# A change to a kernel

A Trainium2 kernel in raw Bass. Each change is traced through the code before it is run; then its result is given, and at the end why.

## The inputs

From the reference program:

~~~python
D_MODEL = 1024
BATCH = 1
SEQ = 1024
DEPTH = 2
DEC_BATCH = 8
DEC_SEQ = 1
PAST_LEN = 1024
PAGE_SIZE = 128
N_MIXERS = 2
N_ATTN_LAYERS = (DEPTH + N_MIXERS - 1) // N_MIXERS
N_RET_LAYERS = DEPTH // N_MIXERS
ATTN_HEAD_DIM = 64
ATTN_HEADS = D_MODEL // ATTN_HEAD_DIM
ATTN_KV_HEADS = 4
WINDOW = 128
ROPE_THETA = 10000.0
RET_KEY_DIM = 256
RET_HEADS = D_MODEL // RET_KEY_DIM
RET_VALUE_DIM = 2 * RET_KEY_DIM
RET_CHUNK = 128
D_FF = 256 * ((8 * D_MODEL // 3 + 255) // 256)
CONV_WIDTH = 3
LN_EPS = 1e-5
GN_EPS = 1e-5
DEEPNORM_ALPHA = (2.0 * DEPTH) ** 0.25
DEEPNORM_BETA = (8.0 * DEPTH) ** -0.25
kernel_name = 'swa_sink_retention_convffn_step'
_drawn_inputs = setup_inputs
def setup_inputs(seed: int = 0) -> dict:
    key = jax.random.key(seed)
    ks = jax.random.split(key, 20)
    def nrm(k, shape, scale):
        return jax.random.normal(k, shape, jnp.float32) * scale
    qkv_dim = (ATTN_HEADS + 2 * ATTN_KV_HEADS) * ATTN_HEAD_DIM
    ret_in_dim = 2 * RET_HEADS * RET_KEY_DIM + 2 * RET_HEADS * RET_VALUE_DIM
    return {
        'x_prompt': nrm(ks[0], (BATCH, SEQ, D_MODEL), 1.0),
        'x_sample': nrm(ks[1], (DEC_BATCH, DEC_SEQ, D_MODEL), 1.0),
        'cache_k_win': nrm(ks[2], (N_ATTN_LAYERS, DEC_BATCH, WINDOW, ATTN_KV_HEADS, ATTN_HEAD_DIM), 1.0),
        'cache_v_win': nrm(ks[3], (N_ATTN_LAYERS, DEC_BATCH, WINDOW, ATTN_KV_HEADS, ATTN_HEAD_DIM), 1.0),
        'state_ret': nrm(ks[4], (N_RET_LAYERS, DEC_BATCH, RET_HEADS, RET_KEY_DIM, RET_VALUE_DIM), 0.1),
        'state_conv': nrm(ks[5], (DEPTH, DEC_BATCH, CONV_WIDTH - 1, D_FF), 1.0),
        'attn_w_qkv': nrm(ks[6], (N_ATTN_LAYERS, D_MODEL, qkv_dim), D_MODEL ** -0.5),
        'attn_sinks': nrm(ks[7], (N_ATTN_LAYERS, ATTN_HEADS), 0.5),
        'attn_w_o': nrm(ks[8], (N_ATTN_LAYERS, ATTN_HEADS * ATTN_HEAD_DIM, D_MODEL), DEEPNORM_BETA * (ATTN_HEADS * ATTN_HEAD_DIM) ** -0.5),
        'ret_w_in': nrm(ks[9], (N_RET_LAYERS, D_MODEL, ret_in_dim), D_MODEL ** -0.5),
        'ret_w_o': nrm(ks[10], (N_RET_LAYERS, RET_HEADS * RET_VALUE_DIM, D_MODEL), DEEPNORM_BETA * (RET_HEADS * RET_VALUE_DIM) ** -0.5),
        'ffn_w_in': nrm(ks[11], (DEPTH, D_MODEL, 2 * D_FF), D_MODEL ** -0.5),
        'ffn_conv_w': nrm(ks[12], (DEPTH, CONV_WIDTH, D_FF), CONV_WIDTH ** -0.5),
        'ffn_conv_b': nrm(ks[13], (DEPTH, D_FF), 0.02),
        'ffn_w_out': nrm(ks[14], (DEPTH, D_FF, D_MODEL), DEEPNORM_BETA * D_FF ** -0.5),
        'ln_mix_g': 1.0 + nrm(ks[15], (DEPTH, D_MODEL), 0.02),
        'ln_mix_b': nrm(ks[16], (DEPTH, D_MODEL), 0.02),
        'ln_ffn_g': 1.0 + nrm(ks[17], (DEPTH, D_MODEL), 0.02),
        'ln_ffn_b': nrm(ks[18], (DEPTH, D_MODEL), 0.02),
    }
def setup_inputs(seed=0):
    import zlib
    import numpy as np
    out = dict(_drawn_inputs(seed))
    spreads = {}
    factors = {'attn_sinks': 46.471, 'ffn_conv_b': 8.0}
    for name, (base, spread) in spreads.items():
        noise = np.random.default_rng([zlib.crc32(name.encode()), seed]).standard_normal(out[name].shape)
        drawn = base * np.exp(spread * noise) if base else spread * noise
        out[name] = __import__('jax').numpy.asarray(drawn.astype(out[name].dtype))
    for name, factor in factors.items():
        out[name] = (out[name] * factor).astype(out[name].dtype)
    return out
~~~

## The kernel

This version passes the check below. Parts that the changes do not touch are left out, as marked.

~~~python
import math
import numpy as np
import concourse.bass as bass
from concourse import mybir
from contextlib import ExitStack
F32 = mybir.dt.float32
F32R = mybir.dt.float32r
ALU = mybir.AluOpType
ACT = mybir.ActivationFunctionType
AXX = mybir.AxisListType.X
P = 128
D = 1024
# ... lines 13 to 16 left out
NCH = 3
# ... lines 18 to 23 left out
RH = 4
# ... lines 25 to 38 left out
NI = RH * NB
# ... lines 40 to 56 left out
def columns(c):
    return slice(c * CH, (c + 1) * CH)
# ... lines 59 to 75 left out
    for ch in range(NCH):
# ... lines 77 to 82 left out
    for ch in range(NCH):
# ... lines 84 to 100 left out
LAST_USE = [max(head_jobs().index(KT * ch + ft) for ch in range(NCH) for ft in (2 * j, 2 * j + 1)) for j in range(4)]
def job_order():
# ... lines 103 to 111 left out
    jobs += [("p", RH - 1, j, ch) for j, ch in last_head_jobs()]
    jobs += [("o", h, q) for h in range(RH - 1) for q in head_jobs()]
# ... lines 114 to 117 left out
def unit_table():
# ... lines 119 to 156 left out
    for i, j in enumerate(LAST_ROWS):
        whole(n + i, (0, 2, 3, 1)[i % 4] if i < 8 else i - 8, J["p", RH - 1, j, NCH - 1])
    n += NT
    s_o = n
    for h in range(RH):
        for j in range(4):
            whole(n + j, j, J["o", h, head_jobs()[LAST_USE[j]]] if h < RH - 1 else J["o3", 0, 2 * KT + 2 * j + 1])
# ... lines 164 to 171 left out
    for _, half, pos, end in UNITS:
# ... lines 173 to 197 left out
def ret_slab(h, j):
    return S_R + BATCH_ROWS.index(j) if h == 0 else S_R + 2 * END_T[RET] + LAST_ROWS.index(j)
# ... lines 200 to 213 left out
FFN_SEMS = {
    "hb0": ("S", "x_in0", 16), "hb1": ("S", "x_in1", 16), "hb2": ("S", "x_in2", 16), "hs_in0": ("S", "x_in3", 16),
    "hs_in1": ("T", "turn_in", 32), "hp0": ("T", "cache_in", 32 * NG), "hp1": ("T", "table_in", 80),
    "xt_raw": ("T", "small", 3 * NB * NG), "xt_hi": ("T", "small2", NB * NG), "xt_lo": ("T", "inv", NB * NG),
# ... lines 218 to 220 left out
    "rt_silu": ("T", "shifted", GH * NB * NG), "back_hi": ("T", "v_in", NB * NG), "back_lo": ("T", "back", (NB + 1) * NG),
# ... lines 222 to 258 left out
def bank_table():
    bank, before, held = {}, {}, {}
    for n, key in enumerate(JOBS):
# ... lines 262 to 277 left out
        elif kind == "p":
            b = 2 + BATCH_ROWS.index(key[2]) if key[1] == 0 else (J[key] - J["p", RH - 1, 4, 0]) % 3
# ... lines 280 to 284 left out
        before[key] = held.get(b)
# ... lines 286 to 290 left out
    h, pair, ch = PAIRS[n]
# ... lines 292 to 296 left out
def fillers():
    out = []
    jobs = [("p", RH - 1, j, ch) for j, ch in last_head_jobs()][LEAD:]
# ... lines 300 to 302 left out
    jobs = [("o", h, q) for h in range(RH - 1) for q in head_jobs()]
# ... lines 304 to 310 left out
FILL = fillers()
def split_plan():
    first = {}
    for key in JOBS:
        if key[0] == "p" and key[1] == RH - 1:
            first.setdefault(S_R + 2 * END_T[RET] + LAST_ROWS.index(key[2]), J[key])
        if key[0] in ("o", "o3"):
            first.setdefault(S_O + 4 * (key[1] if key[0] == "o" else RH - 1) + key[2] % KT // 2, J[key])
    plan, done = {}, U_R + 2 * BATCH + 7 * PAIRS_RET
    for i in range(NI):
        for k in range(1, 5):
            if FILL[i][k]:
                job = J[FILL[i][k][-1]]
                due = sum(d <= job for d in DUE[:U_F1])
                need = sum(first.get(slab, 0) <= job + 4 for slab, _, _, _ in UNITS[:U_F1])
                done = max(done, min(due, max(done + 1, need)))
            plan[i, k] = done
    return plan
PLAN = split_plan()
def planned_slabs(i, k):
    return UNITS[PLAN[i, k] - 1][0] + 1
SAMPLES_BACK = (11, 19, 27, 33)
SAMPLES_PUT = (17, 19, 27, 33)
HEADS_SPLIT = (15, 16, 17, 19, 20, 21, 24, 26, 27, 31, 32, 33)
SEMS = ("w_mean raw_in0 raw_in1 raw_in2 hi_done lo_pool lo_done jobs x_in0 x_in1 x_in2 x_in3 c_in e_in g_in x_hi x_lo yadd "
        "n_sum n_acc n_mean n_half n_cent n_sq n_sum2 n_var n_std n_inv n_scaled n_dx n_px n_x n_hi n_lo y_out "
        "f_in border a_in conv keep silu gate f_out w_sum "
        "p_in prod rot plain out_r0 out_r1 out_p0 out_p1").split()
ATT_SEMS = ("table_in turn_in cache_in rope_t v_in v_fp qk back t_hi t_lo score shifted small small2 expd "
# ... lines 340 to 346 stand in the diff
    return slice(ch * CH, min((ch + 1) * CH, SEQ))
def sample_place(h):
    return slice(4 * h % KT, 4 * h % KT + 4), slice(SEQ, TOK)
SAMPLE_FREE = (("p", RH - 1, 11, NCH - 1), ("p", RH - 1, 11, NCH - 1), ("o", 0, 23), ("o", 1, 23))
def after(eng, sem, value):
    if value > 0:
        eng.wait_ge(sem, value)
def ln_bank(u):
    return (3, 4) if u == 0 else (6, 7)
LAST_SPLIT = (3, 5)
SUM_TILES = 6
def last_columns(half):
    part = slice(half * CH // 2, (half + 1) * CH // 2)
    return slice(2 * CH + part.start, 2 * CH + part.stop), part
def att_before(g, q):
    same = [r for r in range(q) if att_bank(g, r) == att_bank(g, q)]
    return same[-1] if same else None
def own_first(b):
    return b > 0 and b % KR == 0
# ... lines 366 to 369 left out
def build(nc, A):
    ctx = ExitStack()
    with ctx:
# ... lines 373 to 376 left out
        K.R = {n: ctx.enter_context(nc.semaphore("r_" + n)) for n in RET_SEMS}
# ... lines 378 to 393 left out
        K.xh = sb("xh", [P, KT, TOK], F32R)
        K.xl = sb("xl", [P, KT, TOK], F32R)
# ... lines 396 to 490 left out
        K.ob = sb("r_ob", [P, 4, W])
        K.ga = sb("r_ga", [P, RV])
# ... lines 493 to 545 left out
def unit_source(K, n):
    slab, half, _, _ = UNITS[n]
    part = slice(0, SLAB) if half is None else slice(half * HALF, half * HALF + HALF)
    return K.raw[:, slab % RAW, part]
def unit_hi_lo(K, n):
    _, half, pos, _ = UNITS[n]
    if pos >= 12:
        return K.zh[:, (pos - 12) // 2, :], K.zl[:, (pos - 12) // 2, :]
    part = slice(0, SLAB) if half is None else slice(pos % 2 * HALF, pos % 2 * HALF + HALF)
    return K.wh[:, pos // 2, part], K.wl[:, pos // 2, part]
def x_operand(K, sub, n, k):
    q1, q2, q = (slice(at + sub * TQ, at + (sub + 1) * TQ) for at in (0, TH, 0))
    return ((K.xh[:, k, q1], K.xl[:, k, q1]), (K.xh[:, 4 + k, q1], K.xl[:, 4 + k, q1]), (K.t1h[:, k, q], K.t1l[:, k, q]),
            (K.t2h[:, 0, k, q], K.t2l[:, 0, k, q]), (K.t2h[:, 1, k, q], K.t2l[:, 1, k, q]),
            (K.xh[:, 4 + k, q2], K.xl[:, 4 + k, q2]), (K.xh[:, k, q2], K.xl[:, k, q2]))[n]
def x_sum_place(K, n):
    return ((K.t1h[:, :, :], K.t1l[:, :, :], K.t1r[:, :, :]), (K.t2h[:, 0, :, :], K.t2l[:, 0, :, :], K.t2r[:, 0, :, :]),
            (K.t2h[:, 1, :, :], K.t2l[:, 1, :, :], K.t2r[:, 1, :, :]),
            (K.xh[:, 0:4, TH:TOK], K.xl[:, 0:4, TH:TOK], K.xr[:, :, TH:TOK]))[n]
def turn_places(K, r):
    return (K.turn_a[:, 0, :], K.turn_a[:, 1, :]) if r % 2 == 0 else (K.turn_a[:, 2, :], K.turn_b[:, :])
def quarter(r):
    sub, late = r // 2 % 2, r % 2
    at = late * TH + sub * TQ
    return late, sub, slice(at, at + TQ)
# ... lines 571 to 582 left out
def tensor_engine(pe, K):
    S, T, R, bank = K.S, K.T, K.R, K.bank
    wh, wl, xh, xl, ident = K.wh, K.wl, K.xh, K.xl, K.ident
    def tile(s, k):
        hi, lo = unit_hi_lo(K, UNIT_OF_SLAB[s])
        kk = slice(k * P, (k + 1) * P)
# ... lines 589 to 593 left out
    def up_job(key, s, ch):
        free(key)
        c = columns(ch)
        accumulate(pe, bank[BANK[key]][:, 0:CH], [(*tile(s, k), xh[:, k, c], xl[:, k, c]) for k in range(KT)])\
            .then_inc(S["jobs"], 1)
    def up_half(key, s, ch, half):
# ... lines 600 to 602 left out
        for k in range(4 * half, 4 * half + 4):
            ah, al = tile(s, k)
            pe.matmul(out, ah, xh[:, k, c], start=(k == 0), stop=False)
            pe.matmul(out, ah, xl[:, k, c], start=False, stop=False)
            mm = pe.matmul(out, al, xh[:, k, c], start=False, stop=(k == KT - 1))
# ... lines 608 to 632 left out
    def attention(g):
# ... lines 634 to 638 left out
        def project(b):
# ... lines 640 to 651 left out
            t = slice(b * W, b * W + m)
            terms = []
            for k in range(KT):
                kk = slice(k * P, (k + 1) * P)
                terms.append((xh[:, k, t], xl[:, k, t], wh[:, 0:3, kk], wl[:, 0:3, kk]))
            accumulate(pe, o, terms).then_inc(S["jobs"], 1)
        def turn(b):
# ... lines 659 to 671 left out
            t.then_inc(T["back"], 1)
        def scores(b):
# ... lines 674 to 680 left out
            for j in range(2):
                q = slice(W * j, W * j + W)
                passes = ((K.a_qh, K.a_kh), (K.a_qh, K.a_kl), (K.a_ql, K.a_kh))
                for n_pass, (qs, ks) in enumerate(passes):
                    for odd in range(2):
                        r = slice(HD * odd, HD * odd + HD)
# ... lines 687 to 692 left out
        def turn_probs(b):
# ... lines 694 to 696 left out
            for t in range(0 if b else 1, 2):
                for h in range(GH):
                    for half in range(2):
                        r, at = slice(HD * half, HD * half + HD), HD * (GH * t + h)
                        mm = pe.transpose(bank[5 + half][:, at:at + HD], K.a_prob[r, b % 2, h, t * W:(t + 1) * W], ident[r, r])
            mm.then_inc(T["pt"], 1)
        def values(b):
            pe.wait_ge(T["pt_in"], NB * g + b + 1)
            if b >= 1:
                pe.wait_ge(T["heads_lo"], NB * g + b)
# ... lines 707 to 713 left out
        def sample_scores():
# ... lines 715 to 717 left out
            for i in range(NS // 2):
                for half in range(2):
                    r, b = slice(HD * half, HD * half + HD), NS // 2 * half + i
# ... lines 721 to 735 left out
        def sample_values():
            pe.wait_ge(T["s_ptc"], 2 * g + 2)
            pe.matmul(bank[2][0:HD, 0:32], K.a_vs[:, :], K.a_pn[:, :], start=True, stop=False)
            for b in range(NS):
                mm = pe.matmul(bank[2][0:HD, b:32:NS], K.a_vc[:, b, :], K.a_spt[:, b:32:NS], start=False, stop=(b == NS - 1))
            mm.then_inc(T["s_o"], 1)
        def down(q0, q1):
            for q in range(q0, q1):
# ... lines 744 to 747 left out
                if ft == 0:
                    pe.wait_ge(T["heads_lo"], NB * g + min(NB, ((ch + 1) * CH - 1) // W + 1))
# ... lines 750 to 758 left out
                c, f = columns(ch), slice(ft * P, (ft + 1) * P)
# ... lines 760 to 775 left out
        if last:
# ... lines 777 to 794 left out
            sample_values()
# ... lines 796 to 813 left out
        sample_values()
# ... lines 815 to 820 left out
    def product(L, t, sub, n):
# ... lines 822 to 834 left out
        for k in range(4):
            kk = slice(k * P, (k + 1) * P)
# ... lines 837 to 866 left out
        for ch in (1, 2):
# ... lines 868 to 877 left out
        ch, ft = divmod(q, KT)
# ... lines 879 to 939 left out
    def ret_half(key, half):
        _, h, j, ch = key
        if half == 0 and ch == 0:
            wait_slab(pe, S, ret_slab(h, j))
        if key == ("p", RH - 1, 4, 1):
# ... lines 945 to 965 left out
        for ch in (1, 2):
# ... lines 967 to 977 left out
    def ret_pairs(u):
        ret_batch(u)
        for t in range(BATCH, END_T[RET]):
            for sub, n in pair_order(RET, t):
                product(RET, t, sub, n)
        def lead(n0, n1):
            for j, ch in last_head_jobs()[n0:n1]:
                for half in range(2):
                    ret_half(("p", RH - 1, j, ch), half)
        lead(0, LEAD - 1)
        m = 4 * pair_index(RET, END_T[RET])
        for sub in range(2):
            pe.wait_ge(S[f"comb{sub}"], START[f"comb{sub}"] + m)
            pe.wait_ge(S[f"copied{sub}"], START[f"copied{sub}"] + m)
        turn(0)
        lead(LEAD - 1, LEAD)
    def ret_out(key):
        h = key[1] if key[0] == "o" else RH - 1
        ch, ft = divmod(key[2], KT)
        s = S_O + 4 * h + ft // 2
# ... lines 998 to 1004 stand in the diff
            pe.wait_ge(R["state"], 2 * NI)
        free(key)
        c, out, terms = columns(ch), bank[BANK[key]][:, 0:CH], []
        for k in range(4):
            f = slice((2 * k + ft % 2) * P, (2 * k + ft % 2 + 1) * P)
            x = (4 * h + k) % KT
            w_hi, w_lo = unit_hi_lo(K, UNIT_OF_SLAB[s])
            terms.append((w_hi[:, f], w_lo[:, f], xh[:, x, c], xl[:, x, c]))
        accumulate(pe, out, terms).then_inc(S["jobs"], 1)
    def fill(i, s):
        if i < MIXED:
            if s < 4:
                ret_half(FILL[i][s // 2 * 2 + 1][0], s % 2)
            return
        for key in FILL[i][s]:
            ret_out(key)
    turned, inner_bank, kvB, uB, xB = bank[3], bank[4], bank[5], bank[6], bank[7]
    def turn(i):
# ... lines 1023 to 1025 left out
        after(pe, R["ob"], i - 1)
# ... lines 1027 to 1042 left out
    def back(i):
        pe.wait_ge(R["ga"], i + 1)
        if i + 1 < NI:
            pe.wait_ge(R["v_lo"], i + 2)
        for j in range(4):
            mm = pe.transpose(turned[:, j * W:(j + 1) * W], K.ga[:, j * W:(j + 1) * W], ident[:, :])
        mm.then_inc(R["back"], 1)
    def update(i, j):
# ... lines 1051 to 1053 left out
        kk = slice(j * W, (j + 1) * W)
        accumulate(pe, kvB[:, :], [(K.kdh[:, kk], K.kdl[:, kk], K.vh[:, :], K.vl[:, :])]).then_inc(R["kv"], 1)
    def rows(h):
        pe.wait_ge(R["x_in"], 16 * h + 16)
        after(pe, R["ob"], NB * h)
# ... lines 1059 to 1061 left out
    def output(i):
        n = i % NB
        pe.wait_ge(R["i_lo"], i + 1)
        after(pe, R["ga"], i)
        terms = [(K.ih[:, :], K.il[:, :], K.vh[:, :], K.vl[:, :])]
        if n:
            pe.wait_ge(R["q_lo"], i + 1)
            pe.wait_ge(R["s_lo"], rows_of_state(i))
            terms += [(K.qkh[:, j, :], K.qkl[:, j, :], K.sh[:, j, :], K.sl[:, j, :]) for j in range(2)]
        accumulate(pe, uB[:, :], terms).then_inc(R["out_"], 1)
    def sample_out(i):
        h, b = divmod(i, NB)
        pe.wait_ge(R["masks"], h + 1)
        pe.wait_ge(R["outer"], 2 * i + 2)
        if b == 0:
            after(pe, R["x_sum"], h)
        for half in range(2):
            c = slice(half * RV // 2, (half + 1) * RV // 2)
            for j in range(2):
                at = 32 * (2 * half + j)
                mm = pe.matmul(xB[at:at + NS, c], K.qm[:, j, b, :], K.s0[:, i % 2, j, c], start=(b == 0), stop=(b == NS - 1))
        mm.then_inc(R["x_o"], 1)
    def sample_back(h):
        pe.wait_ge(R["x_ga"], h + 1)
        pe.wait_ge(R["ob"], min(NB * (h + 1) + 3, NI))
        after(pe, R["v_lo"], min(NB * (h + 1) + 4, NI))
        for j in range(4):
            mm = pe.transpose(turned[:, j * NS:(j + 1) * NS], K.xv[:, j * W:(j + 1) * W], ident[0:NS, 0:NS])
        mm.then_inc(R["x_back"], 1)
    def period(i):
# ... lines 1092 to 1097 stand in the diff
            back(i - 1)
        if live:
            update(i, 0)
        fill(i, 1)
        if live:
            update(i, 1)
            if n == 0:
                rows(h)
        if i in SAMPLES_BACK:
            sample_back(SAMPLES_BACK.index(i))
        fill(i, 2)
        if live:
            output(i)
# ... lines 1111 to 1118 stand in the diff
    ffn(0, 0)
    ret_pairs(3)
    for i in range(NI + 2):
        period(i)
    last_chunks(lambda q: ret_out(("o3", 0, q)), 6)
    ffn(1, 6)
def scalar_engine(act, K):
    A, S, T, R, bank = K.A, K.S, K.T, K.R, K.bank
    xh, y = K.xh, K.y
    split = [0]
    def split_hi(n):
        slab = UNITS[n][0]
        source, (hi, _) = unit_source(K, n), unit_hi_lo(K, n)
        if sums_before(n):
            act.wait_ge(S["w_sum"], sums_before(n))
        else:
            act.wait_ge(S[f"raw_in{slab % RAW}"], 16 * (slab // RAW) + 16)
        after(act, S["jobs"], DUE[n])
# ... lines 1137 to 1167 left out
    def root(u):
# ... lines 1169 to 1171 left out
    def normal(u, half, n0=0, n1=4):
# ... lines 1173 to 1178 left out
        if L < LN_1FFN:
            act.wait_ge(S["n_x"], 2 * u + half + 1)
            act.activation(xh[:, 4 * half:4 * half + 4, c], y[:, 4 * half:4 * half + 4, c], ACT.Copy).then_inc(S["n_hi"], 1)
# ... lines 1182 to 1201 left out
    def x_hi(n):
        at, to = PIECES[n]
        act.wait_ge(S[f"x_in{n}"], 16)
        act.activation(xh[:, :, at:to], y[:, :, at:to], ACT.Copy).then_inc(S["x_hi"], 1)
    def attention(g):
# ... lines 1207 to 1218 left out
        def t_hi(b):
            act.wait_ge(T["back"], (NB + 1) * g + b + 1)
# ... lines 1221 to 1224 left out
        def exps(b):
            act.wait_ge(T["small"], 3 * (NB * g + b) + 3)
# ... lines 1227 to 1242 left out
        def heads_hi(b):
# ... lines 1244 to 1246 left out
            for h in range(2):
                r = slice(HD * h, HD * h + HD)
# ... lines 1249 to 1279 left out
        if last:
# ... lines 1281 to 1287 left out
            root(0)
# ... lines 1289 to 1339 left out
        b, ch = divmod(n, NCH)
# ... lines 1341 to 1382 left out
    def ffn(L, u):
# ... lines 1384 to 1386 left out
        if L == 0:
            a_in(L, 0, 0)
            root(u + 1)
        else:
            root(u + 1)
# ... lines 1392 to 1398 left out
        root(u + 2)
# ... lines 1400 to 1429 left out
    def last_chunks(u):
        squares(u)
        root(u)
# ... lines 1433 to 1436 left out
        h, pair, ch = PAIRS[n]
# ... lines 1438 to 1464 left out
    def ret_batch(u):
# ... lines 1466 to 1468 left out
        root(u + 1)
# ... lines 1470 to 1478 left out
        root(u + 2)
# ... lines 1480 to 1498 left out
    def ret_pair(t):
# ... lines 1500 to 1525 left out
        act.activation(xh[:, 0:4, TH:TOK], y[:, 0:4, TH:TOK], ACT.Copy).then_inc(S["back_hi"], 1)
        ret_silu(t)
        split_next(1)
    def ret_pairs(u):
# ... lines 1530 to 1534 left out
        for j, ch in last_head_jobs()[:LEAD]:
            project(RH - 1, j, ch)
# ... lines 1537 to 1554 left out
    def gated_out(i):
        act.wait_ge(R["ob"], i + 1)
        act.dma_start(o_rows(A["scr_o"], i), K.ob[:, :, :]).then_inc(R["o_out"], 16)
    def heads_hi(n):
        h, ch = divmod(n, NCH)
        act.wait_ge(R[f"oin{ch}"], 16 * (h + 1))
        for half in range(2):
            k, c = slice(4 * h % KT + 2 * half, 4 * h % KT + 2 * half + 2), own_columns(ch)
            act.activation(xh[:, k, c], K.xl[:, k, c].bitcast(F32), ACT.Copy).then_inc(R["o_hi"], 1)
# ... lines 1564 to 1566 left out
    def decay(i):
        h = i // NB
        act.wait_ge(R[f"st_in{i % 2}"], 16 * (i // 2) + 16)
        act.activation(K.s0[:, i % 2, :, :], K.s0[:, i % 2, :, :], ACT.Copy, scale=K.dec[:, h % 2, W + 4:W + 5])\
            .then_inc(R["decay"], 1)
    def sample_rows(h):
        act.wait_ge(R["rows"], h + 1)
        act.activation(K.xv[:, :], bank[3][0:NS, :], ACT.Copy).then_inc(R["xv"], 1)
        act.wait_ge(R["xv"], h + 1)
        act.dma_start(A["scr_v"][h], K.xv[:, :]).then_inc(R["xv_out"], 16)
    def sample_state_out(i):
        h, b = divmod(i, NB)
        act.wait_ge(R["outer"], 2 * i + 2)
        act.dma_start(A["state_s"][b, h], K.s0[:, i % 2, :, :]).then_inc(R[f"st_out{i % 2}"], 16)
    def heads_root(i):
        act.wait_ge(R["small"], 3 * i + 1)
        act.activation(K.st[:, 3:4], K.st[:, 2:3], ACT.Sqrt).then_inc(R["root"], 1)
    def sample_parts(h):
        c0, c1 = slice(0, RV // 2), slice(RV // 2, RV)
        act.wait_ge(R["x_o"], NB * (h + 1))
        act.wait_ge(R["xv_out"], 16 * min(h + 2, RH))
# ... lines 1588 to 1594 left out
    def sample_put(h):
# ... lines 1596 to 1598 left out
        act.activation(xh[:, k, c], K.xo[:, :, :], ACT.Copy).then_inc(R["xo_hi"], 1)
    def state_hi(i):
        act.wait_ge(R["state"], 2 * i + 2)
        act.wait_ge(R["out_"], i + 1)
        act.activation(K.sh[:, :, :], K.state[i // NB][:, :, :], ACT.Copy).then_inc(R["s_hi"], 1)
    def state_out(h):
        act.wait_ge(R["state"], 2 * NB * (h + 1))
        act.dma_start(A["state_p"][h], K.state[h][:, :, :]).then_inc(R["s_out"], 16)
    def fill(jobs):
        for key in jobs:
            if key[0] == "p":
                project(*key[1:])
    def period(i):
        h, n = divmod(i, NB)
        live = i < NI
        fill(FILL[i][0])
        if live:
            inner_hi(i)
        if 1 <= i <= NI:
            gated_out(i - 1)
        if n == 1 and h:
            sample_parts(h - 1)
# ... lines 1621 to 1630 stand in the diff
            split_planned(i, 1)
# ... lines 1632 to 1639 stand in the diff
            sample_put(SAMPLES_PUT.index(i))
        if i == HEADS_SPLIT[-1]:
            heads_hi(len(HEADS_SPLIT) - 1)
        if live and n == NB - 1:
            state_out(h)
        if i + 1 < NI:
            queries_hi(i + 1)
        if live:
            heads_root(i)
        if i + 1 < NI:
            values_hi(i + 1)
        if live and n < NB - 1:
            state_hi(i)
# ... lines 1653 to 1658 stand in the diff
        if i < NI:
            split_planned(i, 4)
        elif FILL[i][4]:
            split_upto(J[FILL[i][4][-1]], U_F1)
        if i == NI + 1:
            split_upto(J[FILL[i][3][-1]], U_F1 + 2)
    act.wait_ge(S["e_in"], 1)
    act.activation(K.warm[:, :], K.eps[:, :], ACT.Copy)
    x_hi(0)
    split_next(3)
    x_hi(1)
    for g in range(NG):
        attention(g)
    squares(1)
    ffn(0, 0)
    last_chunks(3)
    ret_pairs(3)
    queries_hi(0)
    values_hi(0)
# ... lines 1678 to 1684 left out
    root(10)
# ... lines 1686 to 1696 left out
def vector_engine(dve, K):
    S, T, R, bank = K.S, K.T, K.R, K.bank
    xh, xl, y, ident = K.xh, K.xl, K.y, K.ident
    split = [0]
    def split_lo(n):
        dve.wait_ge(S["hi_done"], n + 1)
        source, (hi, lo) = unit_source(K, n), unit_hi_lo(K, n)
        if n >= U_LAST:
            i = n - U_LAST
            dve.scalar_tensor_tensor(lo, source, K.wm[:, i:i + 1], hi.bitcast(F32), ALU.add, ALU.subtract).then_inc(S["lo_done"], 1)
            return
        dve.tensor_tensor(lo, source, hi.bitcast(F32), ALU.subtract).then_inc(S["lo_done"], 1)
# ... lines 1709 to 1722 left out
        ch, ft = divmod(key[-1], KT)
# ... lines 1724 to 1732 left out
    def centre(u):
        c = columns(u % NCH)
        dve.wait_ge(S["n_mean"], u + 1)
        dve.tensor_tensor(y[:, :, c], y[:, :, c], every(bank[ln_bank(u)[0]][:, 0:CH]), ALU.subtract).then_inc(S["n_cent"], 1)
# ... lines 1737 to 1746 left out
    def scale(u, halves=range(2)):
        b, c = bank[ln_bank(u)[1]], columns(u % NCH)
        dve.wait_ge(S["n_inv"], u + 1)
        for half in halves:
            k = slice(4 * half, 4 * half + 4)
            dve.tensor_tensor(y[:, k, c], y[:, k, c], b[:, 0:CH].rearrange("p (a n) -> p a n", a=1).to_broadcast([P, 4, CH]),
                              ALU.mult).then_inc(S["n_scaled"], 1)
    def normal_lo(u, halves=range(2)):
        c = columns(u % NCH)
        for half in halves:
            k = slice(4 * half, 4 * half + 4)
            dve.wait_ge(S["n_hi"], 2 * u + half + 1)
            dve.tensor_tensor(xl[:, k, c], y[:, k, c], xh[:, k, c].bitcast(F32), ALU.subtract).then_inc(S["n_lo"], 1)
    def x_lo(n):
        at, to = PIECES[n]
        dve.wait_ge(S["x_hi"], n + 1)
        dve.tensor_tensor(xl[:, :, at:to], y[:, :, at:to], xh[:, :, at:to].bitcast(F32), ALU.subtract).then_inc(S["x_lo"], 1)
    def attention(g):
# ... lines 1765 to 1781 left out
        def t_lo(b):
            if b < NB:
                dve.wait_ge(T["t_hi"], 2 * (NB * g + b) + 2)
                dve.tensor_tensor(K.a_ql[:, :], bank[2][:, 0:256], K.a_qh[:, :].bitcast(F32), ALU.subtract).then_inc(T["t_lo"], 1)
                kk = slice(b % KR * W, (b % KR + 1) * W)
                dve.tensor_tensor(K.a_kl[:, kk], bank[2][:, 256:384], K.a_kh[:, kk].bitcast(F32), ALU.subtract)\
                   .then_inc(T["t_lo"], 1)
            else:
                dve.wait_ge(T["back"], (NB + 1) * (g + 1))
# ... lines 1791 to 1794 left out
        def shift(b):
# ... lines 1796 to 1808 left out
            dve.tensor_tensor(st[:, 1, :], st[:, 0, :], sk, ALU.max).then_inc(T["small"], 1)
            dve.wait_ge(T["small"], 3 * (NB * g + b) + 1)
            dve.tensor_scalar(st[:, 2, :], st[:, 1, :], -1.0, None, ALU.mult).then_inc(T["small"], 1)
            dve.tensor_tensor(st[:, 3, :], sk, st[:, 1, :], ALU.subtract).then_inc(T["small"], 1)
# ... lines 1813 to 1818 left out
        def heads_lo(b):
            dve.wait_ge(T["heads_hi"], NB * g + b + 1)
            for h in range(2):
                r = slice(HD * h, HD * h + HD)
                a = dve.tensor_tensor(K.a_ol[r, :, b * W:(b + 1) * W],
                                      bank[7][r, 0:2 * W].rearrange("p (j n) -> p j n", j=2),
                                      K.a_oh[r, :, b * W:(b + 1) * W].bitcast(F32), ALU.subtract)
            a.then_inc(T["heads_lo"], 1)
        def sample_copy():
            dve.wait_ge(T["s_sc"], g + 1)
            for half in range(2):
                hb = slice(NS // 2 * half, NS // 2 * half + NS // 2)
# ... lines 1831 to 1836 left out
        def sample_shift():
# ... lines 1838 to 1844 left out
            dve.tensor_tensor(sst[:, 3:4], skc, sst[:, 1:2], ALU.subtract).then_inc(T["s_mx"], 1)
# ... lines 1846 to 1859 left out
        def sample_heads_split():
# ... lines 1861 to 1863 left out
            dve.tensor_tensor(K.a_ol[:, :, SEQ:TOK], K.a_of[:, :, :], K.a_oh[:, :, SEQ:TOK].bitcast(F32), ALU.subtract)\
# ... lines 1865 to 1873 left out
        for t in range(NB + 1):
# ... lines 1875 to 1887 left out
            if t >= 4:
                heads_lo(t - 4)
            if last and t == NB - 1:
                add_y(0, 4)
        if last:
# ... lines 1893 to 1895 left out
            heads_lo(NB - 3)
# ... lines 1897 to 1904 left out
            heads_lo(NB - 2)
# ... lines 1906 to 1910 left out
            heads_lo(NB - 1)
# ... lines 1912 to 1928 left out
        heads_lo(NB - 3)
# ... lines 1930 to 1934 left out
        heads_lo(NB - 2)
# ... lines 1936 to 1939 left out
        heads_lo(NB - 1)
# ... lines 1941 to 1976 left out
    def combine(L, t, sub, n):
# ... lines 1978 to 1984 left out
        dve.tensor_tensor(out, x, out, ALU.add if n < 3 else ALU.subtract).then_inc(S[f"comb{sub}"], 1)
# ... lines 1986 to 2011 left out
    def xt_raw(L, n):
        one, two = slice(0, TH), slice(TH, TOK)
# ... lines 2014 to 2016 left out
        if n == 0 and L == 1:
            dve.wait_ge(R["s_out"], 16 * RH)
            dve.wait_ge(R["st_out0"], 16 * NI // 2)
            dve.wait_ge(R["st_out1"], 16 * NI // 2)
# ... lines 2021 to 2026 left out
        dve.tensor_tensor(out, a, b, ALU.subtract).then_inc(S["xt_raw"], 1)
    def xt_lo(L, n):
# ... lines 2029 to 2032 left out
        dve.tensor_tensor(lo, raw, hi.bitcast(F32), ALU.subtract).then_inc(S["xt_lo"], 1)
    def h_lo(L, n):
        b, ch = divmod(n, NCH)
# ... lines 2036 to 2038 left out
        dve.tensor_tensor(lo, h_staged(K, n), hi.bitcast(F32), ALU.subtract).then_inc(S["hd_lo"], 1)
# ... lines 2040 to 2083 left out
    def ffn(L, u):
# ... lines 2085 to 2124 left out
        for b in range(N_DOWN - 1):
            mean_free = L == 1 and b == N_DOWN - 2
            next_lo = (11, 14, 21) if b == 0 else (2, 4, 8)
            for q in range(24):
                add(("dn", L, b, q))
                if q in next_lo:
                    h_lo(L, NCH * (b + 1) + next_lo.index(q))
# ... lines 2132 to 2171 left out
        h, pair, ch = PAIRS[n]
# ... lines 2173 to 2225 left out
    def ret_pair(t):
# ... lines 2227 to 2254 left out
        dve.tensor_tensor(xl[:, 0:4, TH:TOK], y[:, 0:4, TH:TOK], xh[:, 0:4, TH:TOK].bitcast(F32), ALU.subtract)\
# ... lines 2256 to 2265 left out
    def rows(i):
# ... lines 2267 to 2270 left out
        dve.tensor_tensor(K.vl[:, :], bank[3][:, :], K.vh[:, :].bitcast(F32), ALU.subtract).then_inc(R["v_lo"], 1)
        dve.wait_ge(R["k_hi"], i + 1)
        dve.scalar_tensor_tensor(K.kdl[:, :], bank[4][:, 0:RK], K.dec[:, h % 2, W:W + 1], K.kdh[:, :].bitcast(F32),
                                 ALU.mult, ALU.subtract).then_inc(R["k_lo"], 1)
# ... lines 2275 to 2277 left out
    def inner_lo(i):
        dve.wait_ge(R["i_hi"], i + 1)
        dve.tensor_tensor(K.il[:, :], K.inn[:, :], K.ih[:, :].bitcast(F32), ALU.subtract).then_inc(R["i_lo"], 1)
    def gated(i):
        dve.wait_ge(R["back"], i + 1)
        dve.wait_ge(R[f"cg{i % 2}"], 16 * (i // 2) + 16)
        after(dve, R["o_out"], 16 * i)
        dve.tensor_tensor(K.ob[:, :, :], bank[3][:, :].rearrange("p (a n) -> p a n", a=4), K.cxg[:, i % 2, :, :], ALU.mult)\
           .then_inc(R["ob"], 1)
    def update(i, j):
        h, n = divmod(i, NB)
        dve.wait_ge(R["kv"], 2 * i + j + 1)
        after(dve, R["s_lo"], rows_of_state(i))
# ... lines 2291 to 2296 left out
    def outer(i):
        dve.wait_ge(R["decay"], i + 1)
        dve.wait_ge(R["vb"], 16 * i + 16)
        for j in range(2):
            dve.scalar_tensor_tensor(K.s0[:, i % 2, j, :], K.vb[:, :], K.k16[:, j, i % NB:i % NB + 1], K.s0[:, i % 2, j, :],
                                     ALU.mult, ALU.add).then_inc(R["outer"], 1)
# ... lines 2303 to 2311 left out
    def norm(i):
        d = K.dec[:, i // NB % 2, :]
        dve.wait_ge(R["out_"], i + 1)
        dve.bn_stats(K.st6[:, :], bank[6][:, :]).then_inc(R["stats"], 1)
        dve.wait_ge(R["stats"], 2 * i + 1)
        dve.bn_aggr(K.st[:, 0:2], K.st6[:, :]).then_inc(R["stats"], 1)
        dve.wait_ge(R["stats"], 2 * i + 2)
        dve.tensor_scalar(K.st[:, 2:3], K.st[:, 1:2], d[:, W + 1:W + 2], EPS, ALU.mult, ALU.add).then_inc(R["small"], 1)
    def norm_rest(i):
        d = K.dec[:, i // NB % 2, :]
        dve.wait_ge(R["root"], i + 1)
        dve.reciprocal(K.st[:, 4:5], K.st[:, 3:4]).then_inc(R["small"], 1)
        dve.wait_ge(R["small"], 3 * i + 2)
        dve.tensor_scalar(K.st[:, 5:6], K.st[:, 4:5], d[:, W + 2:W + 3], None, ALU.mult).then_inc(R["small"], 1)
        dve.wait_ge(R["small"], 3 * i + 3)
        after(dve, R["back"], i)
        dve.tensor_scalar(K.ga[:, :], bank[6][:, :], K.st[:, 0:1], K.st[:, 5:6], ALU.subtract, ALU.mult).then_inc(R["ga"], 1)
    def sample_sums(h):
        c0, c1 = slice(0, RV // 2), slice(RV // 2, RV)
# ... lines 2331 to 2334 left out
        dve.wait_ge(R["x_sum"], h + 1)
        dve.bn_stats(K.xst6[:, :], K.xu[:, :]).then_inc(R["x_stats"], 1)
        dve.wait_ge(R["x_stats"], 2 * h + 1)
        dve.bn_aggr(K.xst[:, 0:2], K.xst6[:, :]).then_inc(R["x_stats"], 1)
        dve.wait_ge(R["x_stats"], 2 * h + 2)
        dve.tensor_scalar(K.xst[:, 2:3], K.xst[:, 1:2], EPS, None, ALU.add).then_inc(R["x_small"], 1)
    def sample_norm_rest(h):
        dve.wait_ge(R["x_root"], h + 1)
        dve.reciprocal(K.xst[:, 4:5], K.xst[:, 3:4]).then_inc(R["x_small"], 1)
        dve.wait_ge(R["x_small"], 2 * h + 2)
        dve.tensor_scalar(K.xv[:, :], K.xu[:, :], K.xst[:, 0:1], K.xst[:, 4:5], ALU.subtract, ALU.mult)\
           .then_inc(R["x_ga"], 1)
    def sample_gated(h):
        dve.wait_ge(R["x_back"], h + 1)
        dve.wait_ge(R["x_ing"], 16 * h + 16)
        after(dve, R["xo_lo"], h)
        dve.tensor_tensor(K.xo[:, :, :], bank[3][:, 0:4 * NS].rearrange("p (a n) -> p a n", a=4), K.xs[:, h % 2, 8:12, :],
                          ALU.mult).then_inc(R["xo"], 1)
    def sample_put(h):
# ... lines 2354 to 2359 stand in the diff
                project(*key[1:])
            else:
                add(key)
# ... lines 2363 to 2372 stand in the diff
            gated(i - 1)
        if live:
            update(i, 0)
            inner_lo(i)
        if i == NI + 1:
            sample_norm_rest(RH - 1)
        fill(FILL[i][1])
        if live:
            update(i, 1)
        if n == 1 and live:
            if h:
                sample_sums(h - 1)
            masks(h)
        if n == 2 and h and live:
            sample_norm(h - 1)
        if i < NI:
# ... lines 2389 to 2409 stand in the diff
        if i < NI:
            split_planned(i, 3)
        fill(FILL[i][4])
        if i < NI:
            split_planned(i, 4)
        elif FILL[i][4]:
            split_upto(J[FILL[i][4][-1]], U_F1)
        if i == NI + 1:
            split_upto(J[FILL[i][3][-1]], U_F1 + 2)
    x_lo(0)
    for s in range(3):
        split_lo(s)
    x_lo(1)
    split[0] = 27
    dve.wait_ge(T["turn_in"], 32)
    for g in range(NG):
        attention(g)
    ffn(0, 0)
    ret_pairs(3)
# ... lines 2429 to 2451 left out
    for half in range(2):
# ... lines 2453 to 2457 left out
        for k in (slice(0, 4), slice(4, 8)):
# ... lines 2459 to 2466 left out
def pool_engine(pool, K):
    S, T, R = K.S, K.T, K.R
    def split_lo(n):
        source, (hi, lo) = unit_source(K, n), unit_hi_lo(K, n)
        pool.wait_ge(S["hi_done"], n + 1)
        pool.tensor_tensor(lo, source, hi.bitcast(F32), ALU.subtract).then_inc(S["lo_pool"], 1)
    def attention(g):
        def key(q):
            return "ao", g, q
        def add_rope(b):
            m = P if b < NB else NS
            pool.wait_ge(T["rope_t"], (NB + 1) * g + b + 1)
            after(pool, T["back"], (NB + 1) * g + max(b - 1, 0))
# ... lines 2480 to 2534 left out
        for ch in range(NCH):
            sums(key, u, ch, 1, KT)
    def weight_sums(L, t):
        m = 4 * pair_index(L, t)
        a, g = (K.raw[:, UNITS[pair_unit(L, t, i)][0] % RAW, :] for i in (0, 2))
        one, two = slice(0, HALF), slice(HALF, SLAB)
# ... lines 2541 to 2543 left out
        pool.tensor_tensor(g[:, one], a[:, one], g[:, one], ALU.subtract).then_inc(S["w_sum"], 1)
        pool.wait_ge(S["w_sum"], m + 2)
        pool.tensor_tensor(a[:, one], g[:, two], a[:, one], ALU.subtract).then_inc(S["w_sum"], 1)
        pool.wait_ge(S["w_sum"], m + 3)
        pool.tensor_tensor(a[:, two], a[:, two], a[:, one], ALU.subtract).then_inc(S["w_sum"], 1)
# ... lines 2549 to 2558 left out
    def ret_turn(t):
# ... lines 2560 to 2562 left out
        for piece in range(4):
# ... lines 2564 to 2567 left out
            pool.tensor_tensor(a[:, c], a[:, c], even, ALU.subtract).then_inc(S["rt_sum"], 1)
# ... lines 2569 to 2576 left out
    def rotate(n):
        pool.wait_ge(S["prod"], 4 * n + 4)
        after(pool, S[f"out_r{n % 2}"], 16 * (n // 2))
        pool.tensor_tensor(K.rot[:, n % 2, 0, :], K.prod[:, 0, :], K.prod[:, 1, :], ALU.subtract).then_inc(S["rot"], 1)
        pool.tensor_tensor(K.rot[:, n % 2, 1, :], K.prod[:, 2, :], K.prod[:, 3, :], ALU.add).then_inc(S["rot"], 1)
    rotated = [0]
    def fill(jobs):
        for key in jobs:
            if key[0] == "p" and key[2] in (1, 3):
                rotate(rotated[0])
                rotated[0] += 1
    def queries_lo(i):
        pool.wait_ge(R["q_hi"], i + 1)
        pool.tensor_tensor(K.qkl[:, :, :], K.cxq[:, i % 2, 0:2, :], K.qkh[:, :, :].bitcast(F32), ALU.subtract).then_inc(R["q_lo"], 1)
    def state_lo(i):
        pool.wait_ge(R["s_hi"], rows_of_state(i) + 1)
        pool.tensor_tensor(K.sl[:, :, :], K.state[i // NB][:, :, :], K.sh[:, :, :].bitcast(F32), ALU.subtract).then_inc(R["s_lo"], 1)
    def heads_lo(n):
        h, ch = divmod(n, NCH)
        for half in range(2):
            k, c = slice(4 * h % KT + 2 * half, 4 * h % KT + 2 * half + 2), own_columns(ch)
            x = K.xl[:, k, c]
            pool.wait_ge(R["o_hi"], 2 * n + half + 1)
            pool.tensor_tensor(x, x.bitcast(F32), K.xh[:, k, c].bitcast(F32), ALU.subtract).then_inc(R["o_lo"], 1)
    def period(i):
        n = i % NB
        fill(FILL[i][0])
        if i in HEADS_SPLIT[:-1]:
            heads_lo(HEADS_SPLIT.index(i))
        fill(FILL[i][1] + FILL[i][2])
        if i + 1 < NI:
# ... lines 2608 to 2615 stand in the diff
        attention(g)
    split_lo(25)
    split_lo(26)
    ffn(0)
    all_sums(lambda q: ("fin", 0, q), 3)
    for n in range(U_R + 2, U_R + 7):
        split_lo(n)
    ret_pairs()
    queries_lo(0)
    for i in range(NI + 2):
        period(i)
    all_sums(lambda q: ("o3", 0, q), 6)
    border(1)
    for n in range(U_F1 + 2, U_F1 + 7):
        split_lo(n)
    ffn(1)
    pool.wait_ge(S["n_mean"], 12)
    n = (KT - 1) * 12
    for ft in range(1, SUM_TILES):
# ... lines 2635 to 2651 left out
def sync_engine(sp, K):
    A, S, T, R = K.A, K.S, K.T, K.R
# ... lines 2654 to 2677 left out
        b, ch = divmod(n, NCH)
# ... lines 2679 to 2693 left out
        for ch in range(NCH):
# ... lines 2695 to 2756 left out
    def queries(i):
        h, n = divmod(i, NB)
        if n == 0 and h < RH - 1:
# ... lines 2760 to 2766 left out
    def values(i):
        h, n = divmod(i, NB)
        if n == 0 and 0 < h < RH - 1:
# ... lines 2770 to 2778 left out
    def gates(i):
        h, n = divmod(i, NB)
        if n == 0 and h < RH - 1:
# ... lines 2782 to 2785 left out
        after(sp, R["ob"], i - 1)
# ... lines 2787 to 2790 left out
    def decays(h):
        after(sp, R["ga"], NB * (h - 1))
        after(sp, R["decay"], NB * (h - 1))
        sp.dma_start(K.dec[:, h % 2, :], A["dec"][h]).then_inc(R["dec_in"], 16)
    def sample_state(i):
        h, b = divmod(i, NB)
        after(sp, R["x_o"], i - 1)
        after(sp, R[f"st_out{i % 2}"], 16 * (i // 2))
        sp.dma_start(K.s0[:, i % 2, :, :], A["state_in"][b, h]).then_inc(R[f"st_in{i % 2}"], 16)
    def sample_values(i):
        h, b = divmod(i, NB)
        if b == 0:
            sp.wait_ge(R["xv_out"], 16 * h + 16)
        after(sp, R["outer"], 2 * i)
        sp.dma_start(K.vb[:, :], A["scr_v"][h, b:b + 1, :].to_broadcast([P, RV])).then_inc(R["vb"], 16)
    def heads(h, ch):
        c, k = own_columns(ch), 4 * h % KT
        sp.dma_start(K.xl[:, k:k + 4, c].bitcast(F32), A["scr_o"][4 * h:4 * h + 4].rearrange("a p n -> p a n")[:, :, c])\
          .then_inc(R[f"oin{ch}"], 16)
    def heads_written(i):
        sp.wait_ge(R["o_out"], 16 * i)
    def heads_landed(ch, n):
        sp.wait_ge(R[f"oin{ch}"], 16 * n)
    def period(i):
        h, n = divmod(i, NB)
        live = i < NI
        if i == 16:
            sp.wait_ge(S["jobs"], J["p", 3, 11, 2])
            heads(0, 2)
        if 1 <= i <= NI:
            slabs_to(planned_slabs(i - 1, 4) + RAW)
        elif i:
# ... lines 2823 to 2828 stand in the diff
            heads(0, 0)
        if n == 3 and h + 1 < RH:
            decays(h + 1)
        if i < NI:
            slabs_to(planned_slabs(i, 1) + RAW)
        elif FILL[i][1]:
            slabs_to(min(due_by(J[FILL[i][1][-1]]), S_F1) + RAW)
        if i in (18, 19, 20):
            heads_written(16)
            heads_landed(i - 18, 1)
            heads(1, i - 18)
        if i == 23:
            heads_written(16 + 3)
            sp.wait_ge(S["jobs"], J["o", 0, 23])
            heads_landed(0, 2)
            heads(2, 0)
        if i == 25:
            heads_written(16 + 6)
            heads_landed(1, 2)
            heads(2, 1)
        if i == 26:
            heads_written(24)
            heads_landed(2, 2)
            heads(2, 2)
        if i == 30:
            heads_written(24 + 3)
            sp.wait_ge(S["jobs"], J["o", 1, 23])
            heads_landed(0, 3)
            heads(3, 0)
        if i == 31:
            heads_written(24 + 6)
            heads_landed(1, 3)
            heads(3, 1)
        if i == 33:
# ... lines 2863 to 2872 stand in the diff
        if i + 2 < NI:
            queries(i + 2)
            values(i + 2)
    def piece(n):
        at, to = PIECES[n]
        sp.dma_start(K.y[:, :, at:to], A["x"][:, :, at:to]).then_inc(S[f"x_in{n}"], 16)
    def table(n, t, sem):
        sp.dma_start(t[tuple([slice(None)] * len(t.shape))], A[n]).then_inc(sem, 16)
    piece(0)
    slabs_to(3)
    sp.dma_start(K.ident[:, :], A["ident"]).then_inc(S["c_in"], 16)
    table("cosT", K.cosT, T["turn_in"])
    table("sinT", K.sinT, T["turn_in"])
    for n in range(1, len(PIECES)):
        piece(n)
    for n, t in (("mask", K.mask), ("sinkb", K.sinkb), ("sinkc", K.sinkc), ("same", K.same)):
        table(n, t, T["table_in"])
    sp.dma_start(K.ones[:, :], A["ones"]).then_inc(T["table_in"], 16)
    for g in range(NG):
# ... lines 2892 to 2906 left out
    sample_state(0)
# ... lines 2908 to 2917 left out
    for half in range(2):
        sp.wait_ge(S["n_x"], 19 + half)
        y_out(slice(4 * half, 4 * half + 4), columns(0))
    for half in range(2):
        sp.wait_ge(S["n_x"], 21 + half)
        y_out(slice(4 * half, 4 * half + 4), columns(1))
    sp.wait_ge(S["n_x"], 23)
    y_out(slice(0, KT), last_columns(0)[0])
    sp.wait_ge(S["n_x"], 24)
    sp.wait_ge(S["n_dx"], 1)
    y_out(slice(0, LAST_SPLIT[1]), last_columns(1)[0])
    sp.wait_ge(S["n_px"], 1)
    y_out(slice(LAST_SPLIT[1], KT), last_columns(1)[0])
    sp.wait_ge(S["y_out"], 16 * 7)
    sp.wait_ge(T["win_out"], 32)
def tables():
    f = np.float32
    pos = np.concatenate([np.arange(SEQ), np.full(NS, SEQ)]).astype(f)
    half = HD // 2
# ... lines 2937 to 2949 left out
    dec = np.zeros((RH, P, W + 5), f)
    for h in range(RH):
# ... lines 2952 to 2967 left out
def kernel(**inputs):
# ... lines 2969 to 2999 left out
    def ret_rows(h, j):
# ... lines 3001 to 3003 left out
        return up_slabs(rin, (2 * D + (j // 4 - 1) * RH * RV + h * RV + j % 4 * P,))
# ... lines 3005 to 3008 left out
    for j in LAST_ROWS:
        slabs += ret_rows(RH - 1, j)
    for h in range(RH):
# ... lines 3012 to 3018 left out
    ins = {
# ... lines 3020 to 3028 left out
        "state_in": a["state_ret"][0].reshape(NS, RH, P, 2, RV),
# ... lines 3030 to 3036 left out
    outs = {
        "y": (P, KT, TOK), "kwin_p": (W, NG, HD), "vwin_p": (W, NG, HD), "kwin_s": (NS, W, NG, HD),
        "vwin_s": (NS, W, NG, HD), "state_p": (RH, P, 2, RV), "state_s": (NS, RH, P, 2, RV),
# ... lines 3040 to 3044 left out
    A["scr"] = nc.dram_tensor("scratch_qkvg", (12 * RH, P, TOK), F32, kind="Internal").ap()
    A["scr_h"] = nc.dram_tensor("scratch_h", (2 * FT, P, TOK), F32, kind="Internal").ap()
    A["scr_v"] = nc.dram_tensor("scratch_rows", (RH, NS, RV), F32, kind="Internal").ap()
# ... lines 3048 to 3054 left out
    return (np.ascontiguousarray(yt[:SEQ])[None], np.ascontiguousarray(yt[SEQ:])[:, None],
            r["kwin_p"][None, None], r["vwin_p"][None, None],
            r["state_p"].reshape(1, 1, RH, RK, RV),
            np.ascontiguousarray(rows[:, None, 0:2]),
            r["kwin_s"][None], r["vwin_s"][None],
            r["state_s"].reshape(1, NS, RH, RK, RV),
            np.stack([past, rows[:, 2:]], axis=2))
~~~

## The check

Each version is built for the chip and then run in the instruction-level simulator with its race detector on. The run must end, and the outputs must be finite and agree with the reference within bounds. A version can fail by a data race, a semaphore race, a deadlock, NaN or inf, wrong values, a read of memory that it has not written, or a refusal by the build. The simulator fills memory that was never written with NaN and refuses most reads of bytes that still belong to an earlier tile.

## Change 1, to the kernel above

~~~diff
--- before.py
+++ after.py
@@ -340,7 +340,7 @@
             "inv probs pt pt_in heads heads_hi heads_lo kv_out win_out s_sc s_scc "
             "s_tr s_mx s_ex s_p s_pt s_ptc s_o s_of s_oh s_ol dchain").split()
 RET_SEMS = ("m_in dec_in cq0 cq1 cv cg0 cg1 turned q_hi q_lo v_hi v_lo k_hi k_lo inner inn i_hi i_lo kv state out_ "
-            "s_hi s_lo stats small root ga back ob o_out o_hi o_lo st_in0 st_in1 st_out0 st_out1 decay outer "
+            "s_hi s_lo stats small root ga back ob o_out o_hi o_lo o_end st_in0 st_in1 st_out0 st_out1 decay outer "
             "x_in x_ing masks rows x_part x_sum xv xv_out vb x_o x_stats x_small x_root x_ga x_back xo xo_hi xo_lo "
             "s_out oin0 oin1 oin2").split()
 def own_columns(ch):
@@ -998,7 +998,10 @@
         if ch == 0 and ft % 2 == 0:
             wait_slab(pe, S, s)
         if ft == 0:
-            pe.wait_ge(R["o_lo"], 2 * (NCH * h + ch) + 2)
+            if (h, ch) == (RH - 1, NCH - 1):
+                pe.wait_ge(R["o_end"], 2)
+            else:
+                pe.wait_ge(R["o_lo"], 2 * (NCH * h + ch) + 2)
             if ch == NCH - 1:
                 pe.wait_ge(R["xo_lo"], h + 1)
         if key == ("o3", 0, 12):
@@ -1092,6 +1095,8 @@
         h, n = divmod(i, NB)
         live = i < NI
         fill(i, 0)
+        if 2 <= i:
+            sample_out(i - 2)
         if live:
             inner(i)
         if 1 <= i <= NI:
@@ -1111,8 +1116,6 @@
         if i + 1 < NI:
             turn(i + 1)
         fill(i, 3)
-        if 1 <= i <= NI:
-            sample_out(i - 1)
         fill(i, 4)
     for g in range(NG):
         attention(g)
@@ -1621,10 +1624,8 @@
         if i == NI + 1:
             sample_root(RH - 1)
         fill(FILL[i][1])
-        if live:
-            decay(i)
-            if n == 0:
-                sample_rows(h)
+        if live and n == 0:
+            sample_rows(h)
         if i in HEADS_SPLIT[:-1]:
             heads_hi(HEADS_SPLIT.index(i))
         if i < NI:
@@ -1632,8 +1633,6 @@
         elif FILL[i][1]:
             split_upto(J[FILL[i][1][-1]], U_F1)
         fill(FILL[i][2])
-        if 1 <= i <= NI:
-            sample_state_out(i - 1)
         if n == 2 and h and live:
             sample_root(h - 1)
         if i in SAMPLES_PUT:
@@ -1653,6 +1652,10 @@
         if MIXED <= i < NI:
             split_planned(i, 2)
         fill(FILL[i][3])
+        if 1 <= i <= NI:
+            sample_state_out(i - 1)
+        if live:
+            decay(i)
         if i < NI:
             split_planned(i, 3)
         fill(FILL[i][4])
@@ -2354,6 +2357,13 @@
         dve.wait_ge(R["xo_hi"], h + 1)
         k, c = sample_place(h)
         dve.tensor_tensor(xl[:, k, c], K.xo[:, :, :], xh[:, k, c].bitcast(F32), ALU.subtract).then_inc(R["xo_lo"], 1)
+    def last_heads_lo():
+        n = NCH * RH - 1
+        for half in range(2):
+            k, c = slice(4 + 2 * half, 6 + 2 * half), own_columns(NCH - 1)
+            dve.wait_ge(R["o_hi"], 2 * n + half + 1)
+            dve.tensor_tensor(xl[:, k, c], xl[:, k, c].bitcast(F32), xh[:, k, c].bitcast(F32), ALU.subtract)\
+               .then_inc(R["o_end"], 1)
     def fill(jobs):
         for key in jobs:
             if key[0] == "p":
@@ -2363,10 +2373,10 @@
     def period(i):
         h, n = divmod(i, NB)
         live = i < NI
+        fill(FILL[i][0])
         if i == NI + 1:
             sample_sums(RH - 1)
             sample_norm(RH - 1)
-        fill(FILL[i][0])
         if live:
             decayed(i)
         if 1 <= i <= NI:
@@ -2389,21 +2399,23 @@
             split_planned(i, 1)
         elif FILL[i][1]:
             split_upto(J[FILL[i][1][-1]], U_F1)
-        if 1 <= i <= NI:
-            outer(i - 1)
+        if i in SAMPLES_BACK:
+            sample_gated(SAMPLES_BACK.index(i))
         fill(FILL[i][2])
         if n == 2 and h and live:
             sample_norm_rest(h - 1)
-        if i in SAMPLES_BACK:
-            sample_gated(SAMPLES_BACK.index(i))
         if live:
             norm(i)
         if i in SAMPLES_PUT:
             sample_put(SAMPLES_PUT.index(i))
+        if i == NI + 1:
+            last_heads_lo()
         if live:
             norm_rest(i)
         if i + 1 < NI:
             rows(i + 1)
+        if 1 <= i <= NI:
+            outer(i - 1)
         if MIXED <= i < NI:
             split_planned(i, 2)
         fill(FILL[i][3])
@@ -2608,8 +2620,6 @@
             queries_lo(i + 1)
         if i < NI and n < NB - 1:
             state_lo(i)
-        if i == HEADS_SPLIT[-1]:
-            heads_lo(len(HEADS_SPLIT) - 1)
         fill(FILL[i][3] + FILL[i][4])
     pool.memset(K.eps[:, :], EPS).then_inc(S["e_in"], 1)
     for g in range(NG):
@@ -2823,6 +2833,8 @@
             slabs_to(min(due_by(J[(FILL[i - 1][4] or FILL[i - 1][3])[-1]]), S_F1) + RAW)
         if live:
             gates(i)
+        if 1 <= i <= NI:
+            sample_values(i - 1)
         if i == 14:
             heads_written(8)
             sp.wait_ge(S["jobs"], J["p", 3, 11, 0])
@@ -2863,10 +2875,8 @@
             heads_written(NI)
             heads_landed(2, 3)
             heads(3, 2)
-        if i + 1 < NI:
-            sample_state(i + 1)
-        if live:
-            sample_values(i)
+        if 1 <= i < NI:
+            sample_state(i)
         if i == 15:
             sp.wait_ge(S["jobs"], J["p", 3, 11, 1])
             heads(0, 1)
~~~

### Trace

1. Hunks in order.
- `RET_SEMS` gains `o_end`.
- PE `ret_out`: the job with h=3, ch=2 waits `o_end` 2 instead of `o_lo` 24.
- PE `period`: `sample_out(i - 1)` after `fill(i, 3)` becomes `sample_out(i - 2)` after `fill(i, 0)` (bank 7, `s0`, `qm`, `x_o`).
- ACT: `decay(i)` and `sample_state_out(i - 1)` move after `fill(FILL[i][3])`, state-out first; `sample_rows` stays.
- DVE: new `last_heads_lo`; `fill(FILL[i][0])` before the period-33 `sample_sums`; `sample_gated` before fill 2; `outer(i - 1)` after `rows(i + 1)`.
- Pool: the last `heads_lo` goes.
- SP: `sample_values` moves one period later, to the top; `sample_state(i)` is issued in period i instead of i-1.

2. `o_end`. Who creates it? The comprehension over `RET_SEMS` that makes `r_` names. The printed lists hold 52 (S), 37 (T) and 60 (R) names, so 149 becomes 150. The Trainium skill's overview gives 256 semaphores per NeuronCore. `FFN_SEMS` reuses old names, so the usable count may be smaller; nothing printed shows a limit between 149 and 150. This stays a residual risk.

3. `o_end` counts. `last_heads_lo` runs only at i=33 and increments twice, once per half; PE waits 2. It waits `o_hi` 23 and 24, because n = 3*4-1 = 11. ACT `heads_hi(11)` at i=33 supplies those. Slices: `4 + 2 * half` matches `4 * h % KT` = 4 for h=3, and `own_columns(2)` matches. Only DVE increments `o_end`. Pool still supplies `o_lo` for n=0..10, at most 22; the largest remaining printed wait is h=3, ch=1: 2*(9+1)+2 = 22. The count fits.

4. Are the bytes ordered? `heads(3,2)` writes `xl`, ACT waits `oin2` 64, writes `xh` and increments `o_hi`; DVE then subtracts in place. The DVE write follows the ACT read of the same half. `sample_put(3)` touches columns `SEQ:TOK`, disjoint from `own_columns(2)`. Both operands are full-partition SBUF views starting in one quadrant; the F32R output is the form Pool's `heads_lo` wrote and other DVE splits write.

5. Can `last_heads_lo` hang? At i=33 SP issues `heads(3, 2)` after `slabs_to` for `FILL[33][1]`, which needs no split that DVE makes after `sample_gated`. It also waits `o_out` of 32 pieces, and `gated_out(31)` is in ACT period 32. ACT reaches `heads_hi(11)` after `sample_put(3)`, which needs `xo` from `sample_gated(3)`, earlier on DVE. PE's `sample_back(3)` sits before `fill(33, 2)`. No edge returns to anything DVE does after `last_heads_lo`.

6. The sample-state ring `s0[:, i % 2]`. First trips: `sample_state(0)` precedes the loop. ACT period 0 does `decay(0)` late. SP period 1 issues `sample_values(0)`, whose `xv_out` 16 comes from `sample_rows(0)` in ACT period 0. DVE period 1 runs `outer(0)` with `decay` 1 and `vb` 16. PE period 2 runs `sample_out(0)` with `outer` 2 and `masks` 1, the latter from DVE period 1. The start closes.

7. Middle trip, i=10. SP `sample_state(10)` waits `x_o` 9 and `st_out0` 80. `x_o` 9 means `sample_out(8)`, at the start of PE period 10; that waits `outer(8)`, in DVE period 9. `st_out0` 80 means five even stores, the last `sample_state_out(8)`, in ACT period 9. Then ACT `decay(10)` waits `st_in0` 96, the sixth even load. The slot is overwritten only after its matmul and its store, and no increment of another use can meet either wait.

8. `vb` has one buffer. `sample_values(9)` in SP period 10 waits `outer` 18, that is `outer(8)` in DVE period 9. `outer(9)` in DVE period 10 waits `vb` 160. Each DMA follows the previous consumer, and one DMA is in flight per semaphore, as the skill's DMA page asks.

9. Is there a cycle between ACT period i and SP period i? `sample_state_out(i - 1)` needs `outer(i - 1)`, which follows `rows(i + 1)` on DVE; that needs `queries_hi(i + 1)` and `values_hi(i + 1)`, earlier in ACT. `norm_rest(i)` needs `heads_root(i)`, also earlier in ACT. `vb` is issued at SP's top. `decay(i)` needs SP to get through period i: `slabs_to(planned_slabs(i, 1) + RAW)` needs `split_planned(i, 1)`, before `decay`. No cycle on these edges.

10. SP's extra waits before `sample_state`. At i=14 SP waits for `J["p", 3, 11, 0]`; `sample_values(13)` is issued before it, so `outer(13)` can run. That projection job needs no `decay(14)`. At i=15 the wait comes after `sample_state(15)`. At i=16 the job wait precedes `sample_values(15)`; period-15 PE work needs only `sample_out(13)`. At i=23 and 30 SP waits on `("o", 0, 23)` and `("o", 1, 23)`. Could those jobs need ACT work after `decay(i)`? The body of `fillers` is left out, so their period is not visible. The job reuses the last weights of its head, and its bank release is a DVE add. A loop would need the job behind something that this SP wait holds up, such as a split made after `decay`; nothing printed shows that.

11. Head boundary, h=1. `sample_out(7)` runs at the start of PE period 9; ACT `sample_parts(0)` in period 9 waits `x_o` 8. PE only needs `outer(7)`, DVE period 8. DVE `sample_sums(0)` then precedes `masks(1)`, which rewrites `qm`. `sample_out(8)` has b=0 and waits `x_sum` 1 and `masks` 2, so bank 7 is not restarted under the ACT read.

12. Last trip. PE i=33 gives `sample_out(31)` and `x_o` 32. ACT i=33 (h=4, n=1) runs `sample_parts(3)`. DVE formerly ran `sample_sums(3)` before `fill(FILL[33][0])`; PE now runs `fill(33, 0)` before `sample_out(31)`, so DVE adds for those jobs might be needed first. The swap makes DVE do them first, which rules out such a cycle. `sample_values(31)` is at i=32, `sample_state_out(31)` at ACT i=32.

13. `sample_gated` earlier. It needs `x_back`; PE's `sample_back` precedes `fill(i, 2)` and waits `ob` 11, `v_lo` 12 and `x_ga` at i=11, all from earlier DVE work. Its `xo_lo` waits (1 at 19, 2 at 27, 3 at 33) are met by `sample_put` at 17, 19 and 27. The guard of bank 3 in `turn` is left out; moving the reader earlier cannot weaken it.

14. `sample_rows(h)` rewriting `xv`: at i=8 the earlier store is known done through `vb`, `outer` and ACT's `outer` wait in period 1. At i=16 the transpose of i=11 reaches ACT through `x_back` and later DVE increments. `dec` stays safe: `decays(h)` waits `decay` 8(h-1), the last reader of that slot.

15. Weighing. No fault was found. The riskiest new access is the DVE in-place write of `xl`, closed by `dve.wait_ge(R["o_hi"], 2 * n + half + 1)` and PE's `o_end` 2. Remaining doubts are the unseen job placement behind the SP waits at 23 and 30, and the semaphore budget. The forecast is a pass.

Verdict before the run: it passes the check (chance of passing: 77 in 100).

### Result

The version passed the check. It also gave the right result on a Trainium2 chip.

## Why change 1 passed

A near version failed with a semaphore race:

~~~text
SemaphoreRace: DVE (I-33328) increments semaphore 220:r_o_lo from 22 to 23 and is not ordered after PE (I-17364)'s wait for it >= 22, which can be met by Pool (I-35896) (incremented it to 21), Pool (I-35898) (incremented it to 22) and also by Pool (I-35896) (incremented it to 21) and this update: on hardware the wait may pass after either.
~~~

From that version to this one:

~~~diff
--- before.py
+++ after.py
@@ -341,5 +341,5 @@
             "s_tr s_mx s_ex s_p s_pt s_ptc s_o s_of s_oh s_ol dchain").split()
 RET_SEMS = ("m_in dec_in cq0 cq1 cv cg0 cg1 turned q_hi q_lo v_hi v_lo k_hi k_lo inner inn i_hi i_lo kv state out_ "
-            "s_hi s_lo stats small root ga back ob o_out o_hi o_lo st_in0 st_in1 st_out0 st_out1 decay outer "
+            "s_hi s_lo stats small root ga back ob o_out o_hi o_lo o_end st_in0 st_in1 st_out0 st_out1 decay outer "
             "x_in x_ing masks rows x_part x_sum xv xv_out vb x_o x_stats x_small x_root x_ga x_back xo xo_hi xo_lo "
             "s_out oin0 oin1 oin2").split()
@@ -999,5 +999,8 @@
             wait_slab(pe, S, s)
         if ft == 0:
-            pe.wait_ge(R["o_lo"], 2 * (NCH * h + ch) + 2)
+            if (h, ch) == (RH - 1, NCH - 1):
+                pe.wait_ge(R["o_end"], 2)
+            else:
+                pe.wait_ge(R["o_lo"], 2 * (NCH * h + ch) + 2)
             if ch == NCH - 1:
                 pe.wait_ge(R["xo_lo"], h + 1)
@@ -2360,5 +2363,6 @@
             k, c = slice(4 + 2 * half, 6 + 2 * half), own_columns(NCH - 1)
             dve.wait_ge(R["o_hi"], 2 * n + half + 1)
-            dve.tensor_tensor(xl[:, k, c], xl[:, k, c].bitcast(F32), xh[:, k, c].bitcast(F32), ALU.subtract).then_inc(R["o_lo"], 1)
+            dve.tensor_tensor(xl[:, k, c], xl[:, k, c].bitcast(F32), xh[:, k, c].bitcast(F32), ALU.subtract)\
+               .then_inc(R["o_end"], 1)
     def fill(jobs):
         for key in jobs:
~~~

The fragile place is the split of the last head's last chunk, which moves from Pool's `heads_lo` to the new `last_heads_lo` on DVE. PE waits for `xl` by counting.

The wait for h=3, ch=1 is `2 * (NCH * h + ch) + 2` = 22. It must mean that Pool has finished both halves of splits 0 to 10, since 11 × 2 = 22.

DVE's split waits for `R["o_hi"]` 23 and 24, which ACT raises, and nothing printed makes it wait for Pool's 22nd increment. In the near version DVE raised `r_o_lo` from 22 to 23. The message says that PE's wait for 22 could be met by Pool's 21 and 22, or by Pool's 21 and DVE's increment. In the second case PE could read the second half of split 10 while Pool had not finished it.

Here `.then_inc(R["o_end"], 1)` and `pe.wait_ge(R["o_end"], 2)` leave `o_lo` to Pool alone, and `o_end` to DVE alone, two increments for one wait. The rule behind the message: an increment that a wait did not count, but that could meet it in place of one it counted, must be ordered after that wait or after the increments that the wait counted. In the kernel before the change, Pool alone made all 24 increments.

The trace in hindsight. The forecast was right. Step 3 decided it: "Only DVE increments `o_end`" and Pool gives `o_lo` at most 22, the largest wait left on it. Recounted, 11 splits of two halves give 22, and the names go from 149 to 150. The pass settles both doubts of step 15: the semaphore budget holds, and the SP waits at 23 and 30 do not hang. Step 10 rested on the left-out body of `fillers` and on a bank table printed only in part; step 13 on the left-out guard in `turn`. Step 3 did not say what sharing `o_lo` would have caused.

To carry over. When part of a counted job moves to another engine, check whether its increments can stand in for the first engine's in an earlier wait on that semaphore. If nothing orders the two engines, a separate semaphore for the moved part keeps each wait's meaning.
